# A change to a kernel

A Trainium2 kernel in Tile for eight cores. Each change is traced through the code before it is run; then its result is given, and at the end why.

## The inputs

From the reference program:

~~~python
D_MODEL = 1024
BATCH = 1
SEQ = 1024
DEPTH = 1
SSD_EXPAND = 2
SSD_D_INNER = SSD_EXPAND * D_MODEL
SSD_HEAD_DIM = 64
SSD_N_HEADS = SSD_D_INNER // SSD_HEAD_DIM
SSD_N_GROUPS = 4
SSD_HEADS_PER_GROUP = SSD_N_HEADS // SSD_N_GROUPS
SSD_D_STATE = 128
SSD_CONV_WIDTH = 4
SSD_CHUNK = 128
SSD_CONV_DIM = SSD_D_INNER + 2 * SSD_N_GROUPS * SSD_D_STATE
DT_MIN = 1e-3
DT_MAX = 1e-1
SC_WIDTH = D_MODEL
SC_CONV_WIDTH = 3
N_BRANCHES = 2
D_FF = 2816
FFN_CONV_WIDTH = 3
EPS = 1e-6
IN_SPLIT_SIZES = (SSD_D_INNER, SSD_CONV_DIM, SSD_N_HEADS,
                  SC_WIDTH, SC_WIDTH, SC_WIDTH, N_BRANCHES * D_MODEL)
D_IN_PROJ = sum(IN_SPLIT_SIZES)
kernel_name = "hybrid_ssd_shortconv_adaln_block"
~~~

The reference program's inputs, by name, type and shape, before any split over the cores:

~~~text
x: bfloat16 [1, 1024, 1024]
c: bfloat16 [1, 1024]
ada_w: bfloat16 [1, 1024, 6144]
ada_b: bfloat16 [1, 6144]
mix_pre_g: bfloat16 [1, 1024]
mix_post_g: bfloat16 [1, 1024]
w_in: bfloat16 [1, 1024, 10272]
ssd_conv_w: bfloat16 [1, 4, 3072]
ssd_conv_b: bfloat16 [1, 3072]
ssd_dt_bias: bfloat16 [1, 32]
ssd_a_log: bfloat16 [1, 32]
ssd_d: bfloat16 [1, 32]
ssd_norm_g: bfloat16 [1, 2048]
w_ssd_out: bfloat16 [1, 2048, 1024]
sc_conv_w: bfloat16 [1, 3, 1024]
w_sc_out: bfloat16 [1, 1024, 1024]
w_o: bfloat16 [1, 1024, 1024]
ffn_pre_g: bfloat16 [1, 1024]
ffn_post_g: bfloat16 [1, 1024]
w_up: bfloat16 [1, 1024, 5632]
ffn_conv_w: bfloat16 [1, 3, 5632]
ffn_conv_b: bfloat16 [1, 5632]
w_down: bfloat16 [1, 2816, 1024]
~~~

## The kernel

This version passes the check below.

~~~python
import concourse.bass as bass
import concourse.tile as tile
from concourse import mybir
from contextlib import ExitStack
G = [list(range(8))]
BF = mybir.dt.bfloat16
F32 = mybir.dt.float32
AL = mybir.AluOpType
AF = mybir.ActivationFunctionType
MESH = ("core_a", "core_b", "hbm")
EPS = 1e-6
SYNC = mybir.DependencyInfo(mybir.DependencyClass.Sync, mybir.DependencyReason.DATA)
def input_shard_spec():
    return {"ada_w": (None, MESH, None), "c": (None, MESH)}
def kernel(tc, ins, outs):
    with ExitStack() as st:
        _body(tc, ins, outs, st)
def _body(tc, ins, outs, st):
    nc = tc.nc
    pid = nc.partition_id()
    ds = bass.ds
    nstream = [0]
    def run(g):
        for _ in g:
            pass
    open_ = st.enter_context
    ET = mybir.EngineType
    reg = ExitStack()
    reg.enter_context(tc.manual_schedule(engines={ET.PE, ET.Activation, ET.DVE, ET.Pool}))
    def exchange(dst, src, kind, pat):
        nstream[0] += 1
        with tc.collective(replica_groups=G, shared_outs=[dst], sems=1, stream="x%d" % nstream[0]) as cc:
            inc = cc.remote_dma_broadcast_einops(dst, src, remote_sem=cc.sems[0], **{kind: pat})
            cc.wait_inc(cc.sems[0], inc, acquire=[dst])
    x_in, w_in = ins["x"][0], ins["w_in"][0]
    loads = []
    def load(out, in_, depth=4):
        d = nc.sync.dma_start(out=out, in_=in_)
        if len(loads) >= depth:
            tc.add_manual_dep(d.ins, loads[-depth].ins.name, SYNC, reason="bounded load queue")
        loads.append(d)
        return d
    kp = lambda ap: ap.rearrange("(k p) n -> p k n", p=128)
    sb = lambda name, bufs=1, side=None, **kw: tc.sbuf_pool(name=name, bufs=bufs, side=side, **kw)
    pers = open_(sb("pers"))
    psm = open_(tc.psum_pool(name="psm", bufs=3))
    psf = open_(tc.psum_pool(name="psf", bufs=1))
    def mm():
        return psm.tile([128, 512], F32, name="mm")
    OB, OC, OX, OZ, OSB, OSC, OSH, OG, OD = 0, 128, 256, 512, 768, 896, 1024, 1152, 1408
    s1s = ExitStack()
    s1 = s1s.enter_context(sb("s1", side="right"))
    tmp = s1s.enter_context(sb("tmp", bufs=2, side="right"))
    mvp = s1s.enter_context(sb("mvp", bufs=4, side="right"))
    es = ExitStack()
    ea = es.enter_context(sb("early"))
    cc_ = ea.tile([128, 1], BF, name="cc_")
    nc.scalar.dma_start(out=cc_[:], in_=ins["c"].rearrange("o p -> p o"))
    adaw = ea.tile([128, 6144], BF, name="adaw")
    load(adaw[:, 0:1024], ins["ada_w"][0, :, 0:1024])
    load(adaw[:, 1024:2048], ins["ada_w"][0, :, 1024:2048])
    rows = ea.tile([96, 128], BF, name="rows")
    rowS = ea.tile([5, 512], BF, name="rowS")
    rowC = ea.tile([3, 128], BF, name="rowC")
    rowF = ea.tile([4, 704], BF, name="rowF")
    r8 = lambda ap: ap.rearrange("(a p) -> a p", p=128)
    nc.scalar.dma_start(out=rows[0:48, :], in_=r8(ins["ada_b"][0]))
    nc.scalar.dma_start(out=rows[48:56, :], in_=r8(ins["mix_pre_g"][0]))
    ident = pers.tile([128, 128], BF, name="ident")
    ones = pers.tile([128, 128], BF, name="ones")
    tri = pers.tile([128, 128], BF, name="tri")
    slow = pers.tile([128, 128], BF, name="slow")
    pair = pers.tile([128, 128], F32, name="pair")
    mh = pers.tile([128, 4], F32, name="mh")
    nc.vector.memset(ones[:], 1.0)
    nc.vector.memset(mh[:], -0.5)
    nc.gpsimd.affine_select(out=ident[:], in_=ones[:], compare_op=AL.is_equal, fill=0.0, base=0,
                            pattern=[[-1, 128]], channel_multiplier=1)
    xts = []
    for t in range(8):
        xt = ea.tile([128, 1024], BF, name="xt%d" % t)
        load(xt[:], x_in[t * 128:(t + 1) * 128, :])
        xts.append(xt)
    wso = pers.tile([128, 16, 1024], BF, name="wso")
    wup = pers.tile([128, 8, 704], BF, name="wup")
    prmG = pers.tile([128, 96], F32, name="prmG")
    prmS = pers.tile([128, 4, 5], F32, name="prmS")
    prmC = pers.tile([128, 3], F32, name="prmC")
    prmF = pers.tile([128, 6, 4], F32, name="prmF")
    mod = pers.tile([128, 48], F32, name="mod")
    a1 = pers.tile([128, 8], F32, name="a1")
    a2 = pers.tile([128, 8], F32, name="a2")
    xres = pers.tile([128, 2, 512], BF, name="xres")
    gb1 = pers.tile([128, 512], BF, name="gb1")
    gb2 = pers.tile([128, 512], BF, name="gb2")
    grecv = pers.tile([128, 8, 2, 256], BF, name="grecv")
    screcv = [pers.tile([128, 8, 64], BF, name="screcv%d" % h) for h in range(2)]
    yrecv = [pers.tile([128, 8, 2, 64], BF, name="yrecv%d" % h) for h in range(2)]
    x1 = [pers.tile([128, 512], F32, name="x1_%d" % h) for h in range(2)]
    win = s1.tile([128, 8, 1412], BF, name="win")
    hT = s1.tile([128, 8, 1024], BF, name="hT")
    dtb = s1.tile([128, 4], BF, name="dtb")
    alog = s1.tile([128, 4], BF, name="alog")
    dcol0 = s1.tile([128, 2], BF, name="dcol0")
    grp = (pid // 2) * 128
    g0 = 8224
    sd = lambda out, in_: nc.sync.dma_start(out=out, in_=in_)
    keep = tc.keep_in_program_order
    pd_ = lambda out, in_: keep(nc.gpsimd.dma_start(out=out, in_=in_))
    def wload(dst, off, n):
        for hk in range(2):
            load(win[:, hk * 4:hk * 4 + 4, dst:dst + n], kp(w_in[hk * 512:hk * 512 + 512, ds(off, n)]))
    scw, scb = ins["ssd_conv_w"][0], ins["ssd_conv_b"]
    wload(OC, grp + 4608, 128)
    for dst, off, n in ((256, grp + 2048, 128), (384, grp + 2560, 128), (0, pid * 256, 256)):
        sd(rowS[0:4, dst:dst + n], scw[:, ds(off, n)])
        sd(rowS[4:5, dst:dst + n], scb[:, ds(off, n)])
    wload(OB, grp + 4096, 128)
    load(win[:, :, OD:OD + 4], kp(w_in[:, ds(pid * 4 + 5120, 4)]))
    wload(OG, pid * 128 + g0, 128)
    wload(OG + 128, pid * 128 + g0 + 1024, 128)
    sd(dtb[:], ins["ssd_dt_bias"][:, ds(pid * 4, 4)].to_broadcast([128, 4]))
    sd(alog[:], ins["ssd_a_log"][:, ds(pid * 4, 4)].to_broadcast([128, 4]))
    wload(OX, pid * 256 + 2048, 256)
    wload(OZ, pid * 256, 256)
    wload(OSC, pid * 128 + 6176, 128)
    wload(OSH, pid * 128 + 7200, 128)
    wload(OSB, pid * 128 + 5152, 128)
    for i in range(4):
        load(adaw[:, 2048 + i * 1024:3072 + i * 1024], ins["ada_w"][0, :, 2048 + i * 1024:3072 + i * 1024])
    for k in range(16):
        load(wso[:, k], ins["w_ssd_out"][0][k * 128:(k + 1) * 128, :])
    def pool_loads():
        for i in range(2):
            for j in range(2):
                pd_(dcol0[i * 64:(i + 1) * 64, j:j + 1], ins["ssd_d"][:, ds(pid * 4 + 2 * j + i, 1)].to_broadcast([64, 1]))
        pd_(rows[56:64, :], r8(ins["ffn_pre_g"][0]))
        pd_(rows[64:72, :], r8(ins["mix_post_g"][0]))
        pd_(rows[72:80, :], r8(ins["ffn_post_g"][0]))
        pd_(rows[80:96, :], r8(ins["ssd_norm_g"][0]))
        pd_(rowC[:], ins["sc_conv_w"][0][:, ds(pid * 128, 128)])
        for dst, off in ((0, pid * 352), (352, pid * 352 + 2816)):
            pd_(rowF[0:3, dst:dst + 352], ins["ffn_conv_w"][0][:, ds(off, 352)])
            pd_(rowF[3:4, dst:dst + 352], ins["ffn_conv_b"][:, ds(off, 352)])
        for h in range(2):
            for d in range(2):
                pd_(xres[d * 64:(d + 1) * 64, h, :], x_in[ds(pid * 64 + h * 512, 64), d * 512:(d + 1) * 512])
    cf = ea.tile([128, 1], F32, name="cf")
    cs = ea.tile([128, 1], BF, name="cs")
    nc.scalar.activation(cf[:], cc_[:], AF.Tanh, scale=0.5)
    nc.vector.tensor_scalar(cf[:], cf[:], 0.5, 0.5, op0=AL.mult, op1=AL.add)
    nc.vector.tensor_tensor(cs[:], cf[:], cc_[:], op=AL.mult)
    def modpart(lo, hi):
        n = hi - lo
        mp = psf.tile([128, 32], F32, name="psc")
        for j in range(n):
            nc.tensor.matmul(mp[:, j:j + 1], adaw[:, (lo + j) * 128:(lo + j + 1) * 128], cs[:], start=True, stop=True)
        src = pers.tile([128, n], F32, name="msrc%d" % lo)
        dst = pers.tile([128, 8, n], F32, name="mdst%d" % lo)
        nc.vector.tensor_copy(src[:], mp[:, 0:n])
        exchange(dst[:], src[:], "repeat", "R p f -> S p R f")
        return dst
    def modsum(dst, lo, hi):
        nc.vector.tensor_reduce(mod[:, lo:hi], dst[:].rearrange("p r n -> p n r"), axis=mybir.AxisListType.X, op=AL.add)
        nc.vector.tensor_tensor(mod[:, lo:hi], mod[:, lo:hi], prmG[:, lo:hi], op=AL.add)
    m0 = modpart(0, 16)
    prt = psf.tile([128, 96], BF, name="tr")
    nc.tensor.transpose(prt[:, 0:56], rows[0:56, :], ident[0:56, 0:56])
    nc.vector.tensor_copy(prmG[:, 0:56], prt[:, 0:56])
    dgs = [ea.tile([128, 128], BF, name="dgt%d" % t) for t in range(8)]
    sss = [ea.tile([128, 1], F32, name="ss%d" % t) for t in range(8)]
    sqs = {e: ea.tile([128, 1024], BF, name="sq" + e) for e in "ad"}
    def sq(t, on_act):
        if on_act:
            nc.scalar.activation(sqs["a"][:], xts[t][:], AF.Square, scale=1.0 / 32, accum_out=sss[t][:])
        else:
            nc.vector.scalar_tensor_tensor(sqs["d"][:], xts[t][:], 1.0 / 1024, xts[t][:], op0=AL.mult, op1=AL.mult, accum_out=sss[t][:])
    def rstd(t):
        nc.vector.tensor_scalar(sss[t][:], sss[t][:], EPS, None, op0=AL.add)
        nc.gpsimd.tensor_tensor(sss[t][:], sss[t][:], mh[:, 0:1], op=AL.pow)
    def dg_(t):
        nc.vector.tensor_scalar(dgs[t][:], ident[:], sss[t][:], None, op0=AL.mult)
    def hpart(hf, kk):
        i = (hf * 8 + kk) % 6
        pt = mm() if i % 2 == 0 else psf.tile([128, 512], F32, name=("pdf", "pea", "pyst")[i // 2])
        for t in range(4):
            nc.tensor.matmul(pt[:, t * 128:(t + 1) * 128], xts[hf * 4 + t][:, kk * 128:(kk + 1) * 128], dgs[hf * 4 + t][:],
                             start=True, stop=True)
        dsth = hT[:, kk, hf * 512:(hf + 1) * 512]
        if kk % 2 == 0:
            nc.scalar.activation(dsth, pt[:], AF.Identity, scale=a1[:, kk:kk + 1], bias=mod[:, kk:kk + 1])
        else:
            nc.vector.tensor_scalar(dsth, pt[:], a1[:, kk:kk + 1], mod[:, kk:kk + 1], op0=AL.mult, op1=AL.add)
    sq(0, True)
    sq(1, False)
    rstd(0)
    sq(2, True)
    rstd(1)
    dg_(0)
    sq(3, True)
    rstd(2)
    dg_(1)
    sq(4, False)
    rstd(3)
    dg_(2)
    sq(5, True)
    dg_(3)
    modsum(m0, 0, 16)
    nc.vector.scalar_tensor_tensor(a1[:], mod[:, 8:16], 1.0, prmG[:, 48:56], op0=AL.add, op1=AL.mult)
    rstd(4)
    for kk in range(8):
        hpart(0, kk)
        if kk == 3:
            rstd(5)
        if kk == 5:
            dg_(4)
            dg_(5)
    sq(6, False)
    sq(7, True)
    rstd(6)
    rstd(7)
    dg_(6)
    dg_(7)
    nc.gpsimd.affine_select(out=tri[:], in_=ones[:], compare_op=AL.is_ge, fill=0.0, base=0,
                            pattern=[[1, 128]], channel_multiplier=-1)
    nc.gpsimd.affine_select(out=slow[:], in_=ones[:], compare_op=AL.is_ge, fill=0.0, base=-1,
                            pattern=[[-1, 128]], channel_multiplier=1)
    nc.gpsimd.memset(pair[:], 0.0)
    for b in (0, 64, -64):
        nc.gpsimd.affine_select(out=pair[:], in_=pair[:], compare_op=AL.not_equal, fill=1.0, base=b,
                                pattern=[[-1, 128]], channel_multiplier=1)
    pool_loads()
    upre = s1.tile([128, 4, 4 + 1024], BF, name="upre")
    nc.gpsimd.memset(upre[:, :, 0:4], 0.0)
    chp = s1.tile([128, 2 + 1024], BF, name="chp")
    nc.gpsimd.memset(chp[:, 0:2], 0.0)
    reg.close()
    reg.enter_context(tc.manual_schedule(engines={ET.PE, ET.Pool}))
    def params_s():
        p = psf.tile([128, 4, 8], BF, name="tr")
        for i in range(4):
            nc.tensor.transpose(p[:, i, 0:5], rowS[:, i * 128:(i + 1) * 128], ident[0:5, 0:5])
        keep(nc.vector.tensor_scalar(prmS[:], p[:, :, 0:5], 0.5, None, op0=AL.mult))
    def params_rest():
        p = psf.tile([128, 96], BF, name="tr")
        nc.tensor.transpose(p[:], rows[:], ident[0:96, 0:96])
        keep(nc.vector.tensor_copy(prmG[:, 56:96], p[:, 56:96]))
        p = psf.tile([128, 7, 4], BF, name="tr")
        for i, (o, n) in enumerate(((0, 128), (128, 128), (256, 96), (352, 128), (480, 128), (608, 96))):
            nc.tensor.transpose(p[0:n, i], rowF[:, o:o + n], ident[0:4, 0:4])
        nc.tensor.transpose(p[:, 6, 0:3], rowC[:], ident[0:3, 0:3])
        pv, fv = (x_[:, 0:6].rearrange("p (v j) c -> p v j c", v=2) for x_ in (p, prmF))
        keep(nc.vector.tensor_copy(fv[:, :, 0:2], pv[:, :, 0:2]))
        nc.vector.tensor_copy(fv[0:96, :, 2], pv[0:96, :, 2])
        nc.vector.tensor_copy(prmC[:], p[:, 6, 0:3])
    xbc = s1.tile([128, 4, 1024], BF, name="xbc")
    state = s1.tile([128, 256], F32, name="state")
    sdec = s1.tile([128, 256], F32, name="sdec")
    ct0 = s1.tile([128, 512], BF, name="ct0")
    cols = (OX, OX + 128, OB, OC)
    yT = [s1.tile([128, 2, 512], BF, name="yT%d" % h) for h in range(2)]
    scs = [s1.tile([128, 512], BF, name="scs%d" % h) for h in range(2)]
    def proj(col, n):
        p = mm()
        for k in range(8):
            (keep if k == 0 else id)(nc.tensor.matmul(p[:], win[:, k, col:col + 128], hT[:, k, n * 512:(n + 1) * 512], start=(k == 0), stop=(k == 7)))
        return p
    accs = {}
    def xhead(i, n, between=None):
        p = proj(cols[i], n)
        if between:
            between()
        o = 4 + n * 512
        nc.scalar.copy(upre[:, i, o:o + 512], p[:])
        accs[i] = tmp.tile([128, 512], BF, name="cacc")
        nc.scalar.activation(accs[i][:], p[:], AF.Identity, scale=prmS[:, i, 3:4], bias=prmS[:, i, 4:5])
        if n:
            nc.gpsimd.tensor_scalar(ct0[:], upre[:, i, o - 3:o + 509], prmS[:, i, 0:1], 1.0, op0=AL.mult, op1=AL.mult)
    def xtail(i, n):
        acc = accs.pop(i)
        o = 4 + n * 512
        def tap(k):
            if n and k == 0:
                return ct0
            t2 = tmp.tile([128, 512], BF, name="ct")
            nc.vector.tensor_scalar(t2[:], upre[:, i, o - 3 + k:o + 509 + k], prmS[:, i, k:k + 1], None, op0=AL.mult)
            return t2
        def add(t2):
            nc.vector.tensor_tensor(acc[:], acc[:], t2[:], op=AL.add)
        ta = tap(2)
        tb = tap(1)
        add(ta)
        ta = tap(0)
        add(tb)
        add(ta)
        th = tmp.tile([128, 512], BF, name="th")
        nc.scalar.activation(th[:], acc[:], AF.Tanh)
        nc.vector.scalar_tensor_tensor(xbc[:, i, n * 512:(n + 1) * 512], th[:], 1.0, acc[:], op0=AL.add, op1=AL.mult)
    def xbc_part(i, n, between=None):
        xhead(i, n, between)
        xtail(i, n)
    zs = {}
    def z_part(j, n):
        p = proj(OZ + j * 128, n)
        th = tmp.tile([128, 512], BF, name="th")
        nc.scalar.activation(th[:], p[:], AF.Tanh, scale=0.5)
        if j == 0:
            zs[n] = s1.tile([128, 2, 512], BF, name="zs")
        nc.vector.scalar_tensor_tensor(zs[n][:, j], th[:], 1.0, p[:], op0=AL.add, op1=AL.mult)
    def sc_part(n):
        p = proj(OSC, n)
        cb = tmp.tile([128, 512], BF, name="th")
        nc.scalar.copy(cb[:], p[:])
        yield
        p = proj(OSH, n)
        o = 2 + n * 512
        nc.vector.tensor_tensor(chp[:, o:o + 512], cb[:], p[:], op=AL.mult)
        yield
        acc = tmp.tile([128, 512], BF, name="cacc")
        nc.vector.tensor_scalar(acc[:], chp[:, o:o + 512], prmC[:, 2:3], None, op0=AL.mult)
        for k in range(2):
            t2 = tmp.tile([128, 512], BF, name="ct")
            s = 2 - k
            nc.vector.tensor_scalar(t2[:], chp[:, o - s:o - s + 512], prmC[:, k:k + 1], None, op0=AL.mult)
            nc.vector.tensor_tensor(acc[:], acc[:], t2[:], op=AL.add)
        p = proj(OSB, n)
        nc.vector.tensor_tensor(scs[n][:], acc[:], p[:], op=AL.mult)
        yield
        exchange(screcv[n][:], scs[n][:].rearrange("p (s t) -> p s t", s=8), "rearrange", "R p S t -> S p R t")
    gts = ea.tile([64, 2, 8, 256], BF, name="gts")
    dtx = s1.tile([128, 8, 4], F32, name="dtx")
    def gates(c):
        pg = mm()
        for k in range(8):
            nc.tensor.matmul(pg[:, 0:260], hT[:, k, c * 128:(c + 1) * 128], win[:, k, OG:OG + 260], start=(k == 0), stop=(k == 7))
        for b in range(2):
            nc.scalar.activation(gts[:, c // 4, 2 * (c % 4) + b], pg[b * 64:(b + 1) * 64, 0:256], AF.Tanh, scale=0.5)
        nc.scalar.copy(dtx[:, c], pg[:, 256:260])
    w32 = lambda n: s1.tile([128, 32], F32, name=n)
    ab, e1, dt, adt, hdt, hdw = (w32(n) for n in ("ab", "e1", "dt", "adt", "hdt", "hdw"))
    dec = s1.tile([128, 64], F32, name="dec")
    adtb = s1.tile([128, 32], BF, name="adtb")
    aex = s1.tile([128, 4], F32, name="aex")
    dcol = s1.tile([128, 2], F32, name="dcol")
    dgD = s1.tile([128, 2, 128], BF, name="dgD")
    def dt_chain_a():
        dtxf = dtx[:].rearrange("p c h -> p (c h)")
        (nc.vector.tensor_tensor(dtx[:], dtx[:], dtb[:].unsqueeze(1).to_broadcast([128, 8, 4]), op=AL.add))
        nc.vector.tensor_scalar(ab[:], dtxf, -1.0, None, op0=AL.mult)
        nc.vector.tensor_tensor(ab[:], ab[:], dtxf, op=AL.max)
        nc.scalar.activation(e1[:], ab[:], AF.Exp, scale=-1.0)
        nc.scalar.activation(e1[:], e1[:], AF.Ln, bias=1.0)
        nc.vector.scalar_tensor_tensor(dt[:], dtxf, 0.0, e1[:], op0=AL.max, op1=AL.add)
        dt3 = dt[:].rearrange("p (c h) -> p c h", h=4)
        nc.vector.tensor_tensor(adt[:].rearrange("p (c h) -> p c h", h=4), dt3,
                                aex[:].unsqueeze(1).to_broadcast([128, 8, 4]), op=AL.mult)
        nc.vector.tensor_copy(adtb[:], adt[:])
    def dt_chain_b():
        pd = psf.tile([128, 64], F32, name="psc")
        nc.tensor.matmul(pd[:, 0:32], slow[:], adtb[:], start=True, stop=True)
        nc.tensor.matmul(pd[:, 32:64], ones[:], adtb[:], start=True, stop=True)
        nc.scalar.activation(dec[:], pd[:], AF.Exp)
        nc.vector.tensor_scalar(hdt[:], dt[:], 0.5, None, op0=AL.mult)
        nc.vector.tensor_tensor(hdw[:], hdt[:], dec[:, 0:32], op=AL.mult)
        keep(nc.vector.tensor_scalar(dcol[:], dcol0[:], 0.5, None, op0=AL.mult))
        for j in range(2):
            nc.vector.tensor_scalar(dgD[:, j], ident[:], dcol[:, j:j + 1], None, op0=AL.mult)
    stbs, pre = {}, {}
    mvt = {}
    def cpre(c):
        cs_ = slice(c * 128, (c + 1) * 128)
        h4 = slice(c * 4, c * 4 + 4)
        mv = mvt[c][:].rearrange("p h l -> p (h l)")
        mT = tmp.tile([128, 4, 128], BF, name="mT")
        pdf = psf.tile([128, 512], F32, name="pdf")
        nc.tensor.matmul(pdf[:], slow[:], mv, start=True, stop=True)
        nc.scalar.activation(mT[:].rearrange("p h l -> p (h l)"), pdf[:], AF.Exp)
        psc = psf.tile([128, 128], F32, name="psc")
        nc.tensor.matmul(psc[:], xbc[:, 2, cs_], xbc[:, 3, cs_], start=True, stop=True)
        cea = None
        if c > 0:
            cea = tmp.tile([128, 4, 128], BF, name="cea")
            pea = psf.tile([128, 512], F32, name="pea")
            nc.tensor.matmul(pea[:], ones[:], mv, start=True, stop=True)
            nc.scalar.activation(cea[:].rearrange("p h l -> p (h l)"), pea[:], AF.Exp)
        sm = tmp.tile([128, 128], BF, name="sm")
        nc.vector.tensor_tensor(sm[:], psc[:], tri[:], op=AL.mult)
        nc.vector.tensor_tensor(mT[:], mT[:], sm[:].unsqueeze(1).to_broadcast([128, 4, 128]), op=AL.mult)
        pt = psf.tile([128, 3, 128], BF, name="tr")
        for i in (2, 0, 1):
            nc.tensor.transpose(pt[:, i], xbc[:, i, cs_], ident[:])
        xb = tmp.tile([128, 3, 128], BF, name="xb")
        nc.scalar.copy(xb[:], pt[:])
        xdt = tmp.tile([128, 4, 64], BF, name="xdt")
        xdw = tmp.tile([128, 4, 64], BF, name="xdw")
        xh = xb[:, 0:2].rearrange("p a (b c) -> p (a b) c", c=64)
        if c < 7:
            nc.gpsimd.tensor_tensor(xdw[:], xh, hdw[:, h4].unsqueeze(2).to_broadcast([128, 4, 64]), op=AL.mult)
        nc.gpsimd.tensor_tensor(xdt[:], xh, hdt[:, h4].unsqueeze(2).to_broadcast([128, 4, 64]), op=AL.mult)
        if c > 0:
            nc.vector.tensor_tensor(cea[:], cea[:], xbc[:, 3, cs_].unsqueeze(1).to_broadcast([128, 4, 128]), op=AL.mult)
        pre[c] = (mT, cea, xb, xdt, xdw)
    def cpost(c):
        n, i4 = c // 4, c % 4
        cs_ = slice(c * 128, (c + 1) * 128)
        ls = slice(i4 * 128, (i4 + 1) * 128)
        mT, cea, xb, xdt, xdw = pre.pop(c)
        pyst = psf.tile([128, 512], F32, name="pyst")
        py = pyst[:, 0:256].rearrange("p (a b) -> p a b", a=2)
        pst = pyst[:, 256:512]
        if c < 7:
            nc.tensor.matmul(pst, xb[:, 2], xdw[:].rearrange("p h c -> p (h c)"), start=True, stop=True)
        for h in range(4):
            if h % 2 == 0:
                nc.tensor.matmul(py[:, h // 2], dgD[:, h // 2], xbc[:, h // 2, cs_], start=True, stop=False)
            o = py[(h % 2) * 64:(h % 2) * 64 + 64, h // 2]
            nc.tensor.matmul(o, xdt[:, h], mT[:, h], start=False, stop=(c == 0))
            if c > 0:
                nc.tensor.matmul(o, stbs[c][:, h * 64:(h + 1) * 64], cea[:, h], start=False, stop=True)
        if c < 7:
            if c == 0:
                nc.vector.tensor_copy(state[:], pst)
            else:
                nc.vector.tensor_tensor(state[:], sdec[:], pst, op=AL.add)
            stbs[c + 1] = tmp.tile([128, 256], BF, name="stb")
            nc.gpsimd.tensor_copy(stbs[c + 1][:], state[:])
            if c < 6:
                nc.gpsimd.tensor_tensor(sdec[:].rearrange("p (h c) -> p h c", c=64), state[:].rearrange("p (h c) -> p h c", c=64),
                                        dec[:, 36 + c * 4:40 + c * 4].unsqueeze(2).to_broadcast([128, 4, 64]), op=AL.mult)
        nc.vector.tensor_tensor(yT[n][:, :, ls], py, zs[n][:, :, ls], op=AL.mult)
        if i4 == 3:
            exchange(yrecv[n][:], yT[n][:].rearrange("p c (s t) -> p c s t", s=8), "rearrange", "R p c S t -> S p R c t")
    def pairsum(s, name):
        p = psf.tile([128, 1], F32, name="psc")
        nc.tensor.matmul(p[:], pair[:], s[:], start=True, stop=True)
        r = L.tile([128, 1], F32, name=name)
        nc.vector.tensor_scalar(r[:], p[:], EPS, None, op0=AL.add)
        nc.gpsimd.tensor_tensor(r[:], r[:], mh[:, 0:1], op=AL.pow)
        return r
    r4 = lambda ap: ap.rearrange("p (r f) -> p r f", f=128)
    def s4_sc(th):
        p = mm()
        for r in range(8):
            for d in range(2):
                nc.tensor.matmul(p[d * 64:(d + 1) * 64, :], screcv[th][:, r], wsc[:, r, d * 512:(d + 1) * 512], start=(r == 0), stop=(r == 7))
        ysc = L.tile([128, 512], BF, name="ysc")
        nc.vector.scalar_tensor_tensor(r4(ysc[:]), grecv[:, 0:4, th, 128:256], 1.0, r4(p[:]), op0=AL.add, op1=AL.mult)
        return ysc
    def s4(th, ysc):
        yf = yrecv[th][:].rearrange("p r c t -> p (r c) t")
        sq = L.tile([128, 16, 64], BF, name="sq4")
        yg = L.tile([128, 16, 64], BF, name="yg")
        nc.scalar.activation(sq[:], yf, AF.Square)
        def gain(g):
            nc.gpsimd.tensor_tensor(yg[:, g * 4:g * 4 + 4], yf[:, g * 4:g * 4 + 4],
                                    prmG[:, 80 + g * 4:84 + g * 4].unsqueeze(2).to_broadcast([128, 4, 64]), op=AL.mult)
        gain(0)
        gain(1)
        yield
        pq = psf.tile([128, 4], F32, name="psc")
        for g in range(4):
            for k in range(4):
                for d in range(2):
                    nc.tensor.matmul(pq[d * 64:(d + 1) * 64, g:g + 1], sq[:, g * 4 + k], ones[:, 0:1], start=(k == 0), stop=(k == 3))
        rg = L.tile([128, 4], F32, name="rg")
        nc.vector.tensor_scalar(rg[:], pq[:], 1.0 / 512, EPS, op0=AL.mult, op1=AL.add)
        nc.gpsimd.tensor_tensor(rg[:], rg[:], mh[:, 0:4], op=AL.pow)
        gain(2)
        gain(3)
        acc = L.tile([128, 512], F32, name="acc")
        for g in range(4):
            yield
            p = mm()
            for k in range(4):
                for d in range(2):
                    nc.tensor.matmul(p[d * 64:(d + 1) * 64, :], yg[:, g * 4 + k], wso[:, g * 4 + k, d * 512:(d + 1) * 512],
                                     start=(k == 0), stop=(k == 3))
            if g == 0:
                nc.scalar.activation(acc[:], p[:], AF.Copy, scale=rg[:, 0:1])
            else:
                nc.vector.scalar_tensor_tensor(acc[:], p[:], rg[:, g:g + 1], acc[:], op0=AL.mult, op1=AL.add)
        mix = L.tile([128, 512], BF, name="mix")
        nc.vector.scalar_tensor_tensor(r4(mix[:]), grecv[:, 0:4, th, 0:128], 1.0, r4(acc[:]), op0=AL.add, op1=AL.mult)
        nc.vector.tensor_tensor(mix[:], mix[:], ysc[th][:], op=AL.add)
        yield
        pt = psm.tile([128, 4, 128], BF, name="mm")
        for j in range(4):
            nc.tensor.transpose(pt[:, j], mix[:, j * 128:(j + 1) * 128], ident[:])
        mixT = L.tile([128, 4, 128], BF, name="mixT")
        nc.scalar.copy(mixT[:], pt[:])
        yield
        pm = mm()
        for k in range(8):
            for d in range(2):
                nc.tensor.matmul(pm[d * 64:(d + 1) * 64, :], mixT[:, k % 4, (k // 4) * 64:(k // 4) * 64 + 64],
                                 wo[:, k, d * 512:(d + 1) * 512], start=(k == 0), stop=(k == 7))
        s2 = L.tile([128, 1], F32, name="s2")
        junk = L.tile([128, 512], F32, name="acc")
        nc.scalar.activation(junk[:], pm[:], AF.Square, scale=0.5 / 32, accum_out=s2[:])
        yield
        r2 = pairsum(s2, "r2")
        s3 = L.tile([128, 1], F32, name="s3")
        nc.vector.scalar_tensor_tensor(x1[th][:], pm[:], r2[:], gb1[:], op0=AL.mult, op1=AL.mult)
        nc.vector.tensor_tensor(x1[th][:], x1[th][:], xres[:, th], op=AL.add)
        junk = L.tile([128, 512], F32, name="acc")
        nc.scalar.activation(junk[:], x1[th][:], AF.Square, scale=1.0 / 32, accum_out=s3[:])
        yield
        r3 = pairsum(s3, "r3")
        xn = L.tile([128, 512], BF, name="mix")
        nc.vector.tensor_scalar(xn[:], x1[th][:], r3[:], None, op0=AL.mult)
        yield
        h2s = L.tile([128, 8, 64], BF, name="h2s")
        pts = [psm.tile([128, 2, 128], BF, name="mm") for _ in range(2)]
        for j in range(4):
            nc.tensor.transpose(pts[j // 2][:, j % 2], xn[:, j * 128:(j + 1) * 128], ident[:])
        for j in range(4):
            for d in range(2):
                kk = d * 4 + j
                o, i_ = h2s[:, kk], pts[j // 2][:, j % 2, d * 64:(d + 1) * 64]
                if j < 2:
                    nc.scalar.activation(o, i_, AF.Identity, scale=a2[:, kk:kk + 1], bias=mod[:, 24 + kk:25 + kk])
                else:
                    nc.vector.tensor_scalar(o, i_, a2[:, kk:kk + 1], mod[:, 24 + kk:25 + kk], op0=AL.mult, op1=AL.add)
        exchange(h2[th][:], h2s[:], "repeat", "R p a b -> S p a R b")
    def mvs(c):
        mvt[c] = mvp.tile([128, 4, 128], BF, name="mv")
        nc.gpsimd.tensor_tensor(mvt[c][:], tri[:].unsqueeze(1).to_broadcast([128, 4, 128]),
                                adt[:, c * 4:c * 4 + 4].unsqueeze(2).to_broadcast([128, 4, 128]), op=AL.mult)
    xbc_part(3, 0, params_s)
    for kk in range(8):
        hpart(1, kk)
    for c in range(8):
        gates(c)
        if c == 1:
            keep(nc.scalar.activation(aex[:], alog[:], AF.Exp))
            keep(nc.vector.tensor_scalar(aex[:], aex[:], -1.0, None, op0=AL.mult))
    dt_chain_a()
    xbc_part(2, 0)
    m1 = modpart(16, 48)
    for c in range(2):
        mvs(c)
    exchange(grecv[0:64], gts[:], "rearrange", "R p h S f -> S p R h f")
    for c in range(2, 4):
        mvs(c)
    xbc_part(0, 0)
    dt_chain_b()
    xbc_part(1, 0)
    z_part(0, 0)
    z_part(1, 0)
    sc = sc_part(0)
    next(sc)
    cpre(0)
    xhead(3, 1)
    params_rest()
    cpre(1)
    xtail(3, 1)
    cpost(0)
    next(sc)
    xhead(2, 1)
    cpre(2)
    xtail(2, 1)
    cpost(1)
    run(sc)
    xhead(0, 1)
    cpre(3)
    xtail(0, 1)
    cpost(2)
    xhead(1, 1)
    cpost(3)
    xtail(1, 1)
    modsum(m1, 16, 48)
    nc.vector.scalar_tensor_tensor(a2[:], mod[:, 32:40], 1.0, prmG[:, 56:64], op0=AL.add, op1=AL.mult)
    gv = pers.tile([128, 16], F32, name="gv")
    nc.vector.scalar_tensor_tensor(gv[:, 0:8], mod[:, 16:24], 0.5, prmG[:, 64:72], op0=AL.mult, op1=AL.mult)
    nc.vector.tensor_tensor(gv[:, 8:16], mod[:, 40:48], prmG[:, 72:80], op=AL.mult)
    es.close()
    L = open_(sb("mid", reuse_waits="tile"))
    wsc = L.tile([128, 8, 1024], BF, name="wsc")
    wo = L.tile([128, 8, 1024], BF, name="wo")
    h2 = [L.tile([128, 8, 8, 64], BF, name="h2_0"), None]
    for k in range(8):
        load(wsc[:, k], ins["w_sc_out"][0][k * 128:(k + 1) * 128, :])
    keep(sd(grecv[64:128, 0:4], grecv[0:64, 4:8]))
    for k in range(8):
        load(wo[:, k], ins["w_o"][0][k * 128:(k + 1) * 128, :])
    for dst, off in ((0, pid * 352), (352, pid * 352 + 2816)):
        for q in range(4):
            load(wup[:, 2 * q:2 * q + 2, dst:dst + 352], kp(ins["w_up"][0][q * 256:q * 256 + 256, ds(off, 352)]))
    mvs(4)
    mvs(5)
    z_part(0, 1)
    z_part(1, 1)
    ysc = {}
    m = s4(0, ysc)
    next(m)
    cpre(4)
    next(m)
    next(m)
    next(m)
    dgb = h2[0][:].rearrange("p a b c -> p (a b c)").rearrange("p (i k c) -> p i k c", k=4, c=128)
    for i in range(4):
        nc.vector.tensor_tensor(dgb[:, i], ident[:].unsqueeze(1).to_broadcast([128, 4, 128]),
                                gv[:, i * 4:i * 4 + 4].unsqueeze(2).to_broadcast([128, 4, 128]), op=AL.mult)
    cpre(5)
    cpost(4)
    next(m)
    ysc[0] = s4_sc(0)
    next(m)
    mvs(6)
    mvs(7)
    sc = sc_part(1)
    next(sc)
    next(m)
    cpre(6)
    next(m)
    for i, gb in enumerate((gb1, gb2)):
        pb = mm()
        for d in range(2):
            nc.tensor.matmul(pb[d * 64:(d + 1) * 64, :], ones[:, 0:64], dgb[:, i * 2 + d].rearrange("p k c -> p (k c)"), start=True, stop=True)
        nc.scalar.copy(gb[:], pb[:])
    cpost(5)
    next(m)
    cpre(7)
    cpost(6)
    next(sc)
    next(m)
    cpost(7)
    next(sc)
    m1 = s4(1, ysc)
    next(m1)
    run(m)
    run(sc)
    next(m1)
    next(m1)
    s1s.close()
    reg.close()
    open_(tc.manual_schedule(engines={ET.PE, ET.Pool, ET.Activation, ET.DVE}))
    ff = open_(sb("ffn", side="right", reuse_waits="tile"))
    ft = open_(sb("ft", bufs=2, side="right", reuse_waits="tile"))
    wd = ff.tile([128, 2, 8, 1024], BF, name="wd")
    ups = [[ff.tile([128, 2 + 1024], BF, name="up%d%d" % (v, j)) for j in range(3)] for v in range(2)]
    h2[1] = ff.tile([128, 8, 8, 64], BF, name="h2_1")
    for v in range(2):
        for j in range(3):
            nc.gpsimd.memset(ups[v][j][:, 0:2], 0.0)
    JN = ((0, 128), (1, 128), (2, 96))
    for j in range(2):
        for r in range(8):
            load(wd[:, j, r], ins["w_down"][0][r * 352 + j * 128:r * 352 + j * 128 + 128, :], depth=2)
    fr = [[ff.tile([128, 8, 64], BF, name="fr%d%d" % (t, j)) for j in range(3)] for t in range(2)]
    def ffn_up(th, j):
        n = JN[j][1]
        o = th * 512
        acs = []
        def conv(v):
            for k in (1, 0):
                t2 = ft.tile([128, 512], BF, name="ft2")
                if k == 0:
                    nc.gpsimd.tensor_scalar(t2[0:n, :], ups[v][j][0:n, o + k:o + k + 512], prmF[0:n, v * 3 + j, k:k + 1], 1.0, op0=AL.mult, op1=AL.mult)
                else:
                    nc.vector.tensor_scalar(t2[0:n, :], ups[v][j][0:n, o + k:o + k + 512], prmF[0:n, v * 3 + j, k:k + 1], None, op0=AL.mult)
                nc.vector.tensor_tensor(acs[v][0:n, :], acs[v][0:n, :], t2[0:n, :], op=AL.add)
        for v in range(2):
            if v:
                yield
            col = v * 352 + j * 128
            pi = v * 3 + j
            up = ups[v][j]
            ac = ft.tile([128, 512], BF, name="ac%d" % v)
            acs.append(ac)
            p = mm()
            for k in range(8):
                nc.tensor.matmul(p[0:n, :], wup[:, k, col:col + n], h2[th][:, k].rearrange("p r t -> p (r t)"),
                                 start=(k == 0), stop=(k == 7))
            nc.scalar.copy(up[0:n, 2 + o:2 + o + 512], p[0:n, :])
            nc.scalar.activation(ac[0:n, :], p[0:n, :], AF.Identity, scale=prmF[0:n, pi, 2:3], bias=prmF[0:n, pi, 3:4])
            conv(v)
            if v:
                sg = ft.tile([128, 512], BF, name="sg")
                nc.scalar.activation(sg[0:n, :], acs[0][0:n, :], AF.Silu)
        dst = fAs[th][j][0:n, :]
        nc.vector.tensor_tensor(dst, sg[0:n, :], ac[0:n, :], op=AL.mult)
        exchange(fr[th][j][0:n], dst.rearrange("p (s t) -> p s t", s=8), "rearrange", "R p S t -> S p R t")
    pos = {}
    def down(th, js):
        if 0 in js:
            pos[th] = psf.tile([128, 512], F32, name=("pdf", "pea")[th])
        po = pos[th]
        for j in js:
            n = JN[j][1]
            for r in range(8):
                lh = fr[th][j][0:n, r]
                for d in range(2):
                    rh = wd[:, j, r, d * 512:(d + 1) * 512] if j < 2 else wso[0:96, r, d * 512:(d + 1) * 512]
                    nc.tensor.matmul(po[d * 64:(d + 1) * 64, :], lh, rh, start=(j == 0 and r == 0), stop=(j == 2 and r == 7))
    def final(th):
        po = pos[th]
        s5 = L.tile([128, 1], F32, name="s2")
        junk = L.tile([128, 512], F32, name="acc")
        nc.scalar.activation(junk[:], po[:], AF.Square, scale=1.0 / 32, accum_out=s5[:])
        yield
        r5 = pairsum(s5, "r2")
        t5 = L.tile([128, 512], F32, name="acc")
        ob = L.tile([128, 512], BF, name="mix")
        nc.vector.scalar_tensor_tensor(t5[:], po[:], r5[:], gb2[:], op0=AL.mult, op1=AL.mult)
        nc.vector.tensor_tensor(ob[:], t5[:], x1[th][:], op=AL.add)
        oall = wso[:, 8 + 4 * th:12 + 4 * th].rearrange("p a (b f) -> p (a b) f", f=512)
        for d in range(2):
            exchange(oall[d * 64:(d + 1) * 64], ob[d * 64:(d + 1) * 64], "repeat", "R p f -> S p R f")
            sd(outs[0][0][th * 512:(th + 1) * 512, d * 512:(d + 1) * 512].rearrange("(r t) f -> t r f", t=64),
               oall[d * 64:(d + 1) * 64])
    fAs = [[ff.tile([128, 512], BF, name="f%d%d" % (t, j)) for j in range(3)] for t in range(2)]
    m = m1
    u = ffn_up(0, 0)
    next(u)
    next(m)
    run(u)
    ysc[1] = s4_sc(1)
    next(m)
    next(m)
    u = ffn_up(0, 1)
    next(u)
    next(m)
    run(u)
    next(m)
    for r in range(8):
        load(wso[0:96, r], ins["w_down"][0][r * 352 + 256:r * 352 + 352, :], depth=2)
    u = ffn_up(0, 2)
    next(u)
    next(m)
    run(u)
    down(0, (0,))
    next(m)
    down(0, (1,))
    run(m)
    down(0, (2,))
    f0 = final(0)
    next(f0)
    run(ffn_up(1, 0))
    run(f0)
    run(ffn_up(1, 1))
    run(ffn_up(1, 2))
    down(1, (0, 1))
    down(1, (2,))
    f1 = final(1)
    next(f1)
    run(f1)
~~~

## The check

Each version is built for the chip and then run in the instruction-level simulator with its race detector on. The run must end, and the outputs must be finite and agree with the reference within bounds. A version can fail by a data race, a semaphore race, a deadlock, NaN or inf, wrong values, a read of memory that it has not written, or a refusal by the build. The simulator fills memory that was never written with NaN and refuses most reads of bytes that still belong to an earlier tile. Tile gives a tile its slot at its first write; tiles of one tag take their slots in the order in which the code first writes them, while other ready work may be reordered; a deadlock over slots is found when the kernel is built.

## Change 1, to the kernel above

~~~diff
--- before.py
+++ after.py
@@ -497,11 +497,11 @@
         s2 = L.tile([128, 1], F32, name="s2")
         junk = L.tile([128, 512], F32, name="acc")
         nc.scalar.activation(junk[:], pm[:], AF.Square, scale=0.5 / 32, accum_out=s2[:])
+        nc.vector.tensor_tensor(x1[th][:], pm[:], gb1[:], op=AL.mult)
         yield
         r2 = pairsum(s2, "r2")
         s3 = L.tile([128, 1], F32, name="s3")
-        nc.vector.scalar_tensor_tensor(x1[th][:], pm[:], r2[:], gb1[:], op0=AL.mult, op1=AL.mult)
-        nc.vector.tensor_tensor(x1[th][:], x1[th][:], xres[:, th], op=AL.add)
+        nc.vector.scalar_tensor_tensor(x1[th][:], x1[th][:], r2[:], xres[:, th], op0=AL.mult, op1=AL.add)
         junk = L.tile([128, 512], F32, name="acc")
         nc.scalar.activation(junk[:], x1[th][:], AF.Square, scale=1.0 / 32, accum_out=s3[:])
         yield
@@ -612,12 +612,12 @@
     next(sc)
     next(m)
     cpre(6)
-    next(m)
     for i, gb in enumerate((gb1, gb2)):
         pb = mm()
         for d in range(2):
             nc.tensor.matmul(pb[d * 64:(d + 1) * 64, :], ones[:, 0:64], dgb[:, i * 2 + d].rearrange("p k c -> p (k c)"), start=True, stop=True)
         nc.scalar.copy(gb[:], pb[:])
+    next(m)
     cpost(5)
     next(m)
     cpre(7)
@@ -625,10 +625,11 @@
     next(sc)
     next(m)
     cpost(7)
-    next(sc)
     m1 = s4(1, ysc)
     next(m1)
     run(m)
+    next(sc)
+    next(m1)
     run(sc)
     next(m1)
     next(m1)
@@ -661,8 +662,6 @@
                     nc.vector.tensor_scalar(t2[0:n, :], ups[v][j][0:n, o + k:o + k + 512], prmF[0:n, v * 3 + j, k:k + 1], None, op0=AL.mult)
                 nc.vector.tensor_tensor(acs[v][0:n, :], acs[v][0:n, :], t2[0:n, :], op=AL.add)
         for v in range(2):
-            if v:
-                yield
             col = v * 352 + j * 128
             pi = v * 3 + j
             up = ups[v][j]
@@ -674,10 +673,13 @@
                                  start=(k == 0), stop=(k == 7))
             nc.scalar.copy(up[0:n, 2 + o:2 + o + 512], p[0:n, :])
             nc.scalar.activation(ac[0:n, :], p[0:n, :], AF.Identity, scale=prmF[0:n, pi, 2:3], bias=prmF[0:n, pi, 3:4])
+            yield
             conv(v)
             if v:
                 sg = ft.tile([128, 512], BF, name="sg")
                 nc.scalar.activation(sg[0:n, :], acs[0][0:n, :], AF.Silu)
+            else:
+                yield
         dst = fAs[th][j][0:n, :]
         nc.vector.tensor_tensor(dst, sg[0:n, :], ac[0:n, :], op=AL.mult)
         exchange(fr[th][j][0:n], dst.rearrange("p (s t) -> p s t", s=8), "rearrange", "R p S t -> S p R t")
@@ -698,12 +700,13 @@
         s5 = L.tile([128, 1], F32, name="s2")
         junk = L.tile([128, 512], F32, name="acc")
         nc.scalar.activation(junk[:], po[:], AF.Square, scale=1.0 / 32, accum_out=s5[:])
+        t5 = L.tile([128, 512], F32, name="acc")
+        nc.vector.tensor_tensor(t5[:], po[:], gb2[:], op=AL.mult)
         yield
         r5 = pairsum(s5, "r2")
-        t5 = L.tile([128, 512], F32, name="acc")
         ob = L.tile([128, 512], BF, name="mix")
-        nc.vector.scalar_tensor_tensor(t5[:], po[:], r5[:], gb2[:], op0=AL.mult, op1=AL.mult)
-        nc.vector.tensor_tensor(ob[:], t5[:], x1[th][:], op=AL.add)
+        nc.vector.scalar_tensor_tensor(ob[:], t5[:], r5[:], x1[th][:], op0=AL.mult, op1=AL.add)
+        yield
         oall = wso[:, 8 + 4 * th:12 + 4 * th].rearrange("p a (b f) -> p (a b) f", f=512)
         for d in range(2):
             exchange(oall[d * 64:(d + 1) * 64], ob[d * 64:(d + 1) * 64], "repeat", "R p f -> S p R f")
@@ -713,35 +716,44 @@
     m = m1
     u = ffn_up(0, 0)
     next(u)
-    next(m)
+    next(u)
+    next(m)
+    next(u)
     run(u)
     ysc[1] = s4_sc(1)
     next(m)
-    next(m)
     u = ffn_up(0, 1)
     next(u)
     next(m)
-    run(u)
+    next(u)
     next(m)
     for r in range(8):
         load(wso[0:96, r], ins["w_down"][0][r * 352 + 256:r * 352 + 352, :], depth=2)
+    next(u)
+    next(m)
+    run(u)
     u = ffn_up(0, 2)
     next(u)
     next(m)
+    next(u)
+    next(u)
+    run(m)
     run(u)
     down(0, (0,))
-    next(m)
     down(0, (1,))
-    run(m)
+    run(ffn_up(1, 0))
+    run(ffn_up(1, 1))
     down(0, (2,))
     f0 = final(0)
+    u = ffn_up(1, 2)
+    next(u)
     next(f0)
-    run(ffn_up(1, 0))
+    next(u)
+    next(u)
+    next(f0)
+    run(u)
     run(f0)
-    run(ffn_up(1, 1))
-    run(ffn_up(1, 2))
     down(1, (0, 1))
     down(1, (2,))
     f1 = final(1)
-    next(f1)
     run(f1)
~~~

### Trace

1. The hunks in order.
 - `s4`, residual: a new DVE `tensor_tensor(x1[th], pm, gb1)` before the yield; the later op becomes `x1*r2 + xres` in place. Touches one `mm` bank, `x1`, `gb1`, `r2`.
 - Main sequence: the eighth `next(m)` moves below the `gb1`/`gb2` loop.
 - Third `next(sc)` moves after `run(m)`; one more `next(m1)` is added before `run(sc)`.
 - `ffn_up`: the yield at the top of v=1 goes; one yield comes before each `conv(v)` and one ends v=0. Tags `ft2`, `ac0`, `ac1`, `sg`, `mm`.
 - `final`: `t5 = po*gb2` before the yield, `ob = t5*r5 + x1` after, and a second yield before the exchange. Tags `acc`, `mix`, `s2`, `r2`; banks `pdf`/`pea`.
 - Tail: a new interleave of `m1`, `u`, `f0` and `down`; the `wso[0:96, r]` loads keep their text.

2. New operands. `nc.vector.tensor_tensor(x1[th][:], pm[:], gb1[:], op=AL.mult)` has one PSUM input of [128,512] F32, one BF SBUF input and an F32 SBUF output. The Trainium skill (PSUM) allows a VectorE instruction one PSUM tensor input, and here it is one. `scalar_tensor_tensor(x1, x1, r2[:], xres[:, th])` reads SBUF only, all starting at partition 0; in place, element for element. `t5` and `ob` have the same forms. Algebra: pm·gb1·r2 + xres is what was computed before, and the intermediate is F32 in both `x1` and `t5`. Legal and equal in value.

3. Does `gb1` exist when `x1` first reads it? Yields of `s4`: Y1 after `gain(1)`, Y2 to Y5 at the heads of g=0..3, Y6 after `mix`, Y7 after `mixT`, Y8 after the `pm` step, Y9, Y10, end. For `m`: next 1 gives Y1; after `cpre(4)` nexts 2, 3, 4 give Y2, Y3, Y4; next 5 gives Y5; `ysc[0] = s4_sc(0)`; next 6 runs g=3 and `mix`, Y6; next 7 gives Y7; `cpre(6)`; the `gb` loop with `nc.scalar.copy(gb[:], pb[:])`; next 8 runs `pm` and reads `gb1`. The moved `next(m)` is what puts the write first. In the old place the read would have preceded it; it does not now.

4. Do `pm` and `po` meet a bank conflict? ACT `Square` and DVE multiply now both read one bank with no data dependence between them. The Trainium skill (PSUM) says that reads against reads by two engines on one bank × quadrant also collide. Here both operands are the same tile object, inside no critical section, and Tile's bank tracker serializes any same-bank pair of two engines within a tensor. The pair is ordered by a generated semaphore, so it costs time only.

5. `mm` has three slots. Is one now held across a yield in a way that blocks PE? `pm` formerly lived from Y7's step into Y9's; now its last reader is the new multiply, before Y8. The `pb` tiles are read in their own loop trip. In `ffn_up`, `p` is read by `nc.scalar.copy` and `nc.scalar.activation` before the new yield, so nothing is held. `pts` takes two slots inside one step. Holding shrank.

6. `sc_part(1)`: next 1 (OSC, `cb` in tag `th`), next 2 before `m`'s tenth step reads `cb`, next 3 (OSB, tags `cacc`, `ct`) now after `run(m)`. `cpre(6)`, `cpre(7)` and `cpost` write none of these tags, and `s1s.close()` still comes after `run(sc)`. The exchange order is `yrecv[1]` (in `cpost(7)`), `h2[0]`, `screcv[1]`, as before, the same program on each core.

7. Pool `L` has `bufs=1`: does early work of `m1` write a tag that `m` still reads? `m1` reaches Y1 before `run(m)`, writing `sq4` and `yg`; `m` read them last in `pq` (next 2) and g=3 (next 6). After `run(m)`, `m1` goes Y2 (`rg`), Y3 (`acc`, g=0) and Y4 (g=1). `m` has finished with `rg`, `acc`, `mix` and `h2s` by then. No wait points backward.

8. Tail counts. `m1` enters at Y4. `ffn_up` now stops at: 1 after v=0's activation, 2 after `conv(0)`, 3 after v=1's activation.
 - u(0,0): stops 1, 2; `m1` to Y5 (g=2); stop 3; end. Then `ysc[1]`; `m1` to Y6 runs g=3 and `mix`, whose read of `ysc[th]` finds the key.
 - u(0,1): stop 1; `m1` Y7; stop 2; `m1` Y8; `wso` loads; stop 3; `m1` Y9; end.
 - u(0,2): stop 1; `m1` Y10; stops 2, 3; `run(m)` issues the `h2[1]` exchange; end.
 - `down(0,(0,))`, `down(0,(1,))`, then `ffn_up(1,0)` reads `h2[1]`, after that exchange.
 - u(1,2): stops 1, 2, 3, end; `f0`: first yield, second yield, end.
 No generator is advanced past its end by a bare `next`.

9. `wso` reuse. The loads overwrite slices 0..7 after g=0 and g=1 of `m1`, which read slices 0..7 in the earlier region. `oall` for th=0 is slices 8..11 and for th=1 12..15; `m1`'s g=2 and g=3 read 8..15 before Y6, long before `run(f0)`. `down(0,(2,))` reads slices 0..7 after their loads. Tile sees each of these local pairs.

10. `ffn_up` bodies. `acs[v]` is appended before the yield; `ac` at the end is the v=1 tile; `sg` is set at v=1. Only one `u` lives at a time, so `ac0`/`ac1` with two slots need nothing from a suspended sibling. `conv(0)` at th=1 reads `up[0:n, 512..1024]`, whose two halo columns the th=0 call wrote. Each `ft2` is consumed by the add right after it.

11. `po` across the new work: `down(0,(0,))` starts `pdf`, and `ffn_up(1,0)` and `(1,1)` use `mm` before `down(0,(2,))` stops it. Could they clear its bits? A `first_mm` clears its own bank × quadrants, by the Trainium skill (PSUM), and `mm` tiles sit in other banks; the two `d` halves of `po` are quadrants 0-1 and 2-3. `psc` is another bank as well. Accumulation survives.

12. `final` on tag `acc`: `junk` (ACT, no reader) then `t5` (DVE, waits for ACT), read by `ob`; `final(1)`'s `junk` comes after that read in code. `s2`: `s5` is written after `m1`'s `pairsum` read. `mix`: `ob` is written after the transposes of `xn` in `run(m)`, and `final(1)`'s `ob` after `f0`'s exchange is issued. With all four engines in program order, each wait points to earlier code: no cycle.

13. Weighing. No step reached a failure. The riskiest new access is the double read of `pm` and `po` by ACT and DVE, closed by Tile's same-bank serialization; next is the early `gb1` read, closed by moving `next(m)` below `nc.scalar.copy(gb[:], pb[:])`. The forecast is that the version passes.

Verdict before the run: it passes the check (chance of passing: 88 in 100).

### Result

The version passed the check.

## Why change 1 passed

A near version read memory that it had not written, or went out of bounds:

~~~text
concourse.bass_interp.WorkerFailure: Worker process crashed during simulation: 1 (exit code 1), 2 (exit code 1), 3 (exit code 1), 4 (exit code 1), 5 (exit code 1), 6 (exit code 1), 7 (exit code 1), 8 (exit code 1)
Worker 1 raised RuntimeError: Attempt to read data for sbuf tensor gb1_170 (id: 36) accessed memory that's uninitialized
(The other workers' errors are in this exception's `raised`, and on stderr.)
~~~

From that version to this one:

~~~diff
--- before.py
+++ after.py
@@ -613,5 +613,4 @@
     next(m)
     cpre(6)
-    next(m)
     for i, gb in enumerate((gb1, gb2)):
         pb = mm()
@@ -619,4 +618,5 @@
             nc.tensor.matmul(pb[d * 64:(d + 1) * 64, :], ones[:, 0:64], dgb[:, i * 2 + d].rearrange("p k c -> p (k c)"), start=True, stop=True)
         nc.scalar.copy(gb[:], pb[:])
+    next(m)
     cpost(5)
     next(m)
~~~

The change adds an earlier reader of `gb1`: `nc.vector.tensor_tensor(x1[th][:], pm[:], gb1[:], op=AL.mult)` now stands before the yield that follows the `pm` matmuls, not after it. For `m = s4(0, ysc)` that step is the eighth `next(m)`. In the passing kernel the eighth `next(m)` came before the loop over `(gb1, gb2)`, and the read of `gb1` fell in the ninth, after it.

Had that `next(m)` stayed above the loop, `gb1` would have been read before its only writer, `nc.scalar.copy(gb[:], pb[:])`, in code order. Tile orders a reader after writes already traced, so a later write gives the read nothing to wait for.

The near version shows this: it differs only in having `next(m)` above the loop, and it stopped with `gb1_170` "accessed memory that's uninitialized". The message names the tensor, not the reader; by the code the first reader is the new multiply. The moved `next(m)` puts the copy first.

`gb2` needs no such move: its new reader in `final` comes long after the loop. The second new overlap, ACT and DVE both reading `pm` or `po`, stays ordered because Tile serializes two engines on one bank of a tensor. The rule on unwritten reads comes from the check's text and the message.

The trace in hindsight. The forecast was right. Step 3 decided it: it counted the yields of `s4`, put the `gb1` read in the eighth `next(m)` and found the loop now ahead of it, which is the place where the near version failed. Step 6 is terse in "next 2 before `m`'s tenth step reads `cb`": the reader of `cb` is `sc_part`, in `nc.vector.tensor_tensor(chp[:, o:o + 512], cb[:], p[:], op=AL.mult)`, and its second `next(sc)` precedes `m`'s tenth `next(m)`, so the statement holds. Step 5 is loose in "from Y7's step into Y9's": `pm` was written in the eighth `next(m)`, which ends at Y8, and last read in the ninth, which ends at Y9; its conclusion that the holding shrank stands. The pass settles the doubts about a deadlock over `mm` slots and tag `acc` at the build, and the one about the `wso` reuse for the simulator only; a run on a chip is not run.

To carry over. When a change moves a read to an earlier stage of a generator, count the yields to find which `next` now issues it, and check that the writer of that buffer stands before that call in the main sequence.
